# A change to a kernel

A Trainium2 kernel in raw Bass. Each change is traced through the code before it is run; then its result is given, and at the end why.

## The inputs

From the reference program:

~~~python
D_MODEL = 1024
BATCH = 1
SEQ = 256
DEPTH = 2
HEAD_DIM = 64
MEM_LEN = 256
MEM_HEADS = 4
MEM_WIDTH = MEM_HEADS * HEAD_DIM
MIX_WIDTH = D_MODEL
CONV_CH = MIX_WIDTH - MEM_WIDTH
CONV_WIDTH = 31
SWA_Q_HEADS = 12
SWA_KV_HEADS = 4
SWA_GROUP = SWA_Q_HEADS // SWA_KV_HEADS
SWA_Q_WIDTH = SWA_Q_HEADS * HEAD_DIM
SWA_KV_WIDTH = SWA_KV_HEADS * HEAD_DIM
WINDOW = 128
BLOCK = 128
D_FF_DENSE = 2816
N_EXPERTS = 8
TOP_K = 2
D_FF_EXPERT = 3584
N_EVEN = (DEPTH + 1) // 2
N_ODD = DEPTH // 2
RMS_EPS = 1e-6
LN_EPS = 1e-5
ALIBI_MAX_BIAS = 8.0
NEG_INF = -1e30
ROT_DIM = HEAD_DIM // 4
ROPE_THETA = 500000.0
DIL_GROUPS = ((128, 1), (512, 4), (2048, 16))
HEADS_PER_DIL_GROUP = 2
N_HEADS_A = len(DIL_GROUPS) * HEADS_PER_DIL_GROUP
N_HEADS_B = 6
N_HEADS_M = 4
MOBA_BLOCK = 256
MOBA_TOPK = 3
MOBA_Q_CHUNK = 32
N_MEM = 256
D_FF = 4 * D_MODEL
N_BRANCH = 3
WIDTH_A = N_HEADS_A * HEAD_DIM
WIDTH_A_OUT = HEADS_PER_DIL_GROUP * HEAD_DIM
WIDTH_B = N_HEADS_B * HEAD_DIM
def setup_inputs(seed=0):
    out = dict(first_inputs(seed))
    for name, value in second_inputs(seed + 1).items():
        if name != "x":
            out[name + "_2"] = value
    return out
def setup_inputs(seed=0):
    import zlib
    import numpy as np
    out = dict(_drawn_inputs(seed))
    spreads = {}
    factors = {'mem_norm_g': 4.192,
     'mem_k_norm_g': 8.0,
     'cv_memq_norm_g': 8.0,
     'sw_q_norm_g': 3.449,
     'sw_k_norm_g': 3.804,
     'sw_memq_norm_g': 8.0,
     'norm_mix_2': 3.961,
     'norm_mem_2': 8.0}
    for name, (base, spread) in spreads.items():
        noise = np.random.default_rng([zlib.crc32(name.encode()), seed]).standard_normal(out[name].shape)
        drawn = base * np.exp(spread * noise) if base else spread * noise
        out[name] = jnp.asarray(drawn.astype(out[name].dtype))
    for name, factor in factors.items():
        out[name] = (out[name] * factor).astype(out[name].dtype)
    return out
~~~

## The kernel

This version passes the check below. Parts that the changes do not touch are left out, as marked.

~~~python
import numpy as np
import concourse.bass as bass
from concourse import mybir
from contextlib import ExitStack
F32, F32R, I32 = mybir.dt.float32, mybir.dt.float32r, mybir.dt.int32
ACT, ALU, AX = mybir.ActivationFunctionType, mybir.AluOpType, mybir.AxisListType
P = 128
T = 2
S = T * P
D = 1024
KD = D // P
HD = 64
# ... lines 13 to 19 left out
NE, FFE = 8, 3584
KE = FFE // P
FF2 = 4096
TURN = 8
MAXJOB = 2 * TURN + 1
SLOTS = 4
GATHER_AT = 5
DEEP = 7
LOOK = 3
# ... lines 29 to 32 left out
FULL = [2, 2, 2, 2]
PANELS_A = 3 * 4 + 2 + 4 + 8 + (FF1 // 256) * 4 + 2 * (FF1 // 256) + 12 + 8
# ... lines 35 to 44 left out
    at, out = 0, {}
# ... lines 46 to 58 left out
    for i, (at, n) in enumerate(plan):
# ... lines 60 to 70 left out
def pair_stats(stat, i, n):
    lows = stat[:, 96:108] if n > 1 else stat[:, 80 + 4 * (i % 4):84 + 4 * (i % 4)]
    top = stat[:, 108:112] if n > 1 else lows
    c = 112 + 8 * (i % 4)
    return lows, top, stat[:, c:c + 4], stat[:, c + 4:c + 8]
def build(nc, d):
    ctx = ExitStack()
    with ctx:
        cursor = [16512]
        def sb(name, shape, dt, at=None):
            size = int(np.prod(shape[1:])) * 4
            if at is None:
                at = cursor[0]
                cursor[0] += (size + 31) // 32 * 32
            return nc.alloc_sbuf_tensor_at(name, shape, dt, offset=at)
        raw = sb("raw", [P, SLOTS, 1024], F32)
        qkT = sb("qkT", [P, 14, S], F32)
        deep = sb("deep", [P, DEEP, 1024], F32, 16512)
# ... lines 89 to 92 left out
        xhi = sb("xhi", [P, KD, S], F32R)
        xlo = sb("xlo", [P, KD, S], F32R)
        region = cursor[0]
# ... lines 96 to 100 left out
        tokhi = sb("tokhi", [P, T, D], F32R, region + 28672)
        toklo = sb("toklo", [P, T, D], F32R, region + 36864)
# ... lines 103 to 118 left out
        SMX = sb("SMX", [P, TILES_SMX, T, S], F32)
        scratch = SMX[:, :, :, :].rearrange("p a c d -> p (a c d)")
# ... lines 121 to 136 left out
        stat = sb("stat", [P, 160], F32)
        def norm_cols(w, back=0):
            c = 2 * ((w.n["n"] - back) % 4)
            return stat[:, c:c + T]
# ... lines 141 to 148 left out
        n2 = sb("n2", [P, 24], F32)
        jobpos = sb("jobpos", [P, T, MAXJOB], F32, region + 61952)
        jobgate = sb("jobgate", [P, T, MAXJOB], F32, region + 62112)
# ... lines 152 to 159 stand in the diff
            c, m = SM[name]
            return small[:, c + a:c + a + (m if n is None else n)]
        def co(name, a=0, n=None):
            c, m = CO[name]
            return const[:, c + a:c + a + (m if n is None else n)]
        ident = co("ident")
        mask = {k: co(k) for k in ("dist", "win", "dil4", "dil16", "causal")}
        L = [ctx.enter_context(nc.psum_tensor(f"L{i}", [P, 512], F32)) for i in range(4)]
        SC = [ctx.enter_context(nc.psum_tensor(f"SC{i}", [P, 512], F32)) for i in range(2)]
        TB = [ctx.enter_context(nc.psum_tensor(f"TB{i}", [P, 512], F32)) for i in range(2)]
        def sem(name):
            return ctx.enter_context(nc.semaphore(name))
        class Signals:
            def __init__(self, q):
# ... lines 174 to 181 left out
                self.tfree = sem(q + "tfree")
# ... lines 183 to 207 left out
        s_deep = [sem(f"s_deep{i}") for i in range(DEEP)]
# ... lines 209 to 213 left out
        s_pre = sem("s_pre")
# ... lines 215 to 236 left out
        s_frdy = sem("s_frdy")
        s_h = sem("s_h")
# ... lines 239 to 244 stand in the diff
        s_sel = sem("s_sel")
        s_gat = sem("s_gat")
        s_xhi = sem("s_xhi")
        s_xj = sem("s_xj")
# ... lines 249 to 266 left out
        class Walk:
# ... lines 268 to 274 left out
            def at(self, kind, plus=0):
                v = self.n[kind] + plus
                return v if self.it is None else self.it * self.per[kind] + v
# ... lines 278 to 287 left out
            def end(self, kinds):
# ... lines 289 to 297 left out
            def link(self, ins):
                self.need(self.mark(ins))
# ... lines 300 to 318 left out
        def _(e):
# ... lines 320 to 330 left out
            first = 26
            panels(A, lambda i: d["w1"][2 * SLOTS + i], first - 2 * SLOTS, 2 * SLOTS)
            e.wait_ge(A.tdone, 8)
            e.dma_start(mbuf[:, :, :], d["mem2"].rearrange("(t p) n -> p t n", p=P)).then_inc(s_mem2, 16)
            rest = PANELS_A - first
            turns = rest // SLOTS
            with e.Fori(0, turns) as k:
                for i in range(SLOTS):
                    p = first + i
                    e.wait_ge(A.lo, k * SLOTS + (p + 1))
                    e.dma_start(raw[:, p % SLOTS, :], d["w1"][bass.ds(k * SLOTS + p, 1)].rearrange("a p n -> p (a n)")
                                ).then_inc(A.raw[p % SLOTS], 16)
# ... lines 343 to 357 stand in the diff
                    expert = e.value_load(tab[0:1, bass.ds(it * TURN + (x + 1), 1)], min_val=0, max_val=NE - 1)
                    for p in range(DEEP, PANELS_M):
                        expert_panel(expert, p, p % DEEP, it * (TURN * PANELS_M) + (x * PANELS_M + p - DEEP + split))
                    follower = e.value_load(tab[0:1, bass.ds(it * TURN + (x + 2), 1)], min_val=0, max_val=NE - 1)
                    for i in range(DEEP):
                        expert_panel(follower, i, i, it * (TURN * PANELS_M) + ((x + 1) * PANELS_M - DEEP + split + i))
            for i in range(DEEP):
                e.wait_ge(s_deep[i], turns * (TURN * 16 * PANELS_M // DEEP) + 16)
# ... lines 366 to 378 left out
        def _(e):
            e.memset(halfneg[:, :], -0.5).then_inc(s_lnp, 1)
            e.wait_ge(s_lnp, 1)
            def power(ready, v, src, n, done):
                e.wait_ge(ready, v)
                e.tensor_tensor(src, src, halfneg[:, 0:1].to_broadcast([P, n]), ALU.pow).then_inc(done, 1)
# ... lines 385 to 430 left out
        def _(e):
            act = nc.scalar.activation
            def split_to(w, target):
                while w.split < target:
                    p = w.split
                    w.split += 1
                    slots, loaded, first = w.ring
                    depth = len(loaded)
                    slot, base = (p - first) % depth, 16 * ((p - first) // depth + 1)
                    e.wait_ge(loaded[slot], base if w.it is None else w.it * (16 * w.per["p"] // depth) + base)
                    q = p + 1
                    e.wait_ge(w.s.used, q if w.it is None else w.it * w.per["p"] + q)
                    act(whi[:, p % SLOTS, :], slots[:, slot, :], ACT.Copy).then_inc(w.s.hi, 1)
# ... lines 444 to 500 left out
            def attention(w, pairs, slots, out=output_bank, between=None, parts=False):
                plan = score_slots(slots)
                def exps(i):
                    n, causal, sinks, _ = pairs[i]
                    at = plan[i][0]
                    _, top, den, sunk = pair_stats(stat, i, n)
# ... lines 507 to 559 left out
            e.wait_ge(s_pre, 1)
            act(stat[:, 8:9], u[:, 0, 0:1], ACT.Square)
            e.wait_ge(s_in[2], 16)
            act(junk[:, 0, :], h[:, 0, :], ACT.Square, accum_out=norm_cols(w)[:, 0:1]).then_inc(w.s.nss, 1)
# ... lines 564 to 566 left out
            act(hn[:, 1, :], h[:, 1, :], ACT.Copy, scale=norm_cols(w, 1)[:, 1:2]).then_inc(s_xr, 1)
# ... lines 568 to 642 left out
            turned_late(w, lambda k: sp("swn", k, 1))
# ... lines 644 to 648 left out
            head_rows(w, [(qkT[:, 2 * i:2 * i + 2, :], 2, sp("swq")) for i in range(3)]
                      + [(qkT[:, 6:8, :], 2, sp("swk")), (qkT[:, 8:10, :], 2, sp("swmq"))])
            attention(w, [(1, True, SWA_PAIRS[i], i) for i in range(6)] + [(1, False, None, 6 + i) for i in range(2)],
                      SLOTS_SWA)
# ... lines 653 to 658 stand in the diff
            e.wait_ge(w.s.nr, w.n["n"])
# ... lines 660 to 669 stand in the diff
                i.then_inc(s_xhi, 1)
            def hidden_hi(c):
                e.wait_ge(w.s.tdone, w.at("t", 1))
                bank = TB[w.n["t"] % 2][:, :].rearrange("p (a s) -> p a s", s=P)
# ... lines 674 to 684 stand in the diff
                    for c in range(FFE // 256):
                        chunk(w, 4, last)
                        complete(w)
                        g = w.n["g"] - 1
                        e.wait_ge(s_act, it * (TURN * 14) + (x * 14 + FF1 // 256 + max(c - 1, 0)))
                        act(sg[:, c % 2, 0:256], L[2 * (g % 2)][:, 0:256], ACT.Silu).then_inc(s_silu, 1)
# ... lines 691 to 694 left out
                            act(selT[:, :, 0:HD], TB[w.n["t"] % 2][:, 0:S].rearrange("p (t s) -> p t s", t=T)[:, :, 0:HD],
                                ACT.Copy).then_inc(w.s.thi, 1)
                            w.n["t"] += 1
# ... lines 698 to 705 stand in the diff
                        chunk(w, KE // 2, last)
                        complete(w)
                        g = w.n["g"] - 1
                        act(outhi[:, c, :], L[2 * (g % 2)][:, :], ACT.Copy).then_inc(s_oh, 1)
                w.end("pgt")
            w.after(turns)
            w = Walk(e, B, B.va)
            for l in range(2):
                w.layer(l)
                last = 2 * PANELS_B
                split_to(w, LOOK)
                e.wait_ge(s_par, l + 1)
                turned(w, lambda k: n2[:, k:k + 1], chi)
                e.wait_ge(s_h, turns * (2 * TURN) + 8)
# ... lines 720 to 813 left out
                for c in range(8):
# ... lines 815 to 819 left out
                    for b in range(2):
# ... lines 821 to 823 left out
                        act(sg[:, b, :], L[2 * (g % 2) + b][:, :], ACT.Relu).then_inc(s_r2, 1)
# ... lines 825 to 839 left out
        def _(e):
            v = nc.vector
            def split_to(w, target):
                while w.split < target:
                    p = w.split
                    w.split += 1
                    q = p + 1
                    slots, loaded, first = w.ring
                    e.wait_ge(w.s.hi, q if w.it is None else w.it * w.per["p"] + q)
                    v.tensor_tensor(wlo[:, p % SLOTS, :], slots[:, (p - first) % len(loaded), :], whi[:, p % SLOTS, :].bitcast(F32),
                                    ALU.subtract).then_inc(w.s.lo, 1)
# ... lines 851 to 863 left out
            def mean_square(w):
                e.wait_ge(w.s.nss, w.at("n", 1))
                v.tensor_scalar(norm_cols(w), norm_cols(w), 1.0 / D, EPS, ALU.mult, ALU.add).then_inc(w.s.nms, 1)
# ... lines 867 to 879 left out
            def turned_group(w, q, gain, out=None):
# ... lines 881 to 888 left out
                i.then_inc(w.s.tfree, 1)
# ... lines 890 to 917 left out
            def turned_heads(w, groups):
                for dst, n, scale in groups:
                    e.wait_ge(w.s.thi, w.at("t", 1))
                    bank = TB[w.n["t"] % 2][:, 0:n * S].rearrange("p (a s) -> p a s", s=S)
                    v.tensor_scalar(dst[:, :, P:S], bank[:, :, P:S], scale, None, ALU.mult).then_inc(w.s.tfree, 1)
# ... lines 923 to 932 left out
            def attention(w, pairs, slots, out=output_bank, scored=None, between=None, parts=False):
# ... lines 934 to 937 left out
                def scores(i, part=None):
# ... lines 939 to 941 left out
                    lows, top, _, _ = pair_stats(stat, i, n)
# ... lines 943 to 1023 left out
            e.drain().then_inc(A.tfree, 2)
            e.drain().then_inc(A.sfree, 4)
            e.drain().then_inc(A.ofree, 2)
            v.memset(u[:, :, 0:PAD], 0.0).then_inc(s_pre, 1)
            v.memset(zeros[:, :], 0.0)
            last = PANELS_A
            e.wait_ge(s_x1, 16)
            w.link(v.tensor_tensor_reduce(out=junk[:, 1, :], in0=h[:, 1, :], in1=h[:, 1, :], op0=ALU.mult, op1=ALU.add,
                                          scale=1.0, scalar=0.0, accum_out=norm_cols(w)[:, 1:2]))
# ... lines 1033 to 1036 left out
            v.tensor_scalar(hn[:, 0, :], h[:, 0, :], norm_cols(w, 1)[:, 0:1], None, ALU.mult).then_inc(s_xr, 1)
            e.wait_ge(s_in[0], 16)
            e.wait_ge(s_in[1], 16)
# ... lines 1040 to 1048 stand in the diff
                    split_to(w, q + 2)
            marks, ends = [None, None], [None] * 3
            w.taps = 0
            def taps(n):
                for i in range(w.taps, w.taps + n):
                    c, tap, f = i // (2 * TAPS_V), i // 2 % TAPS_V, i % 2
                    k = 2 * c + f
                    tapw = sp("dww", k * TAPS + tap, 1)
                    if tap == 0:
                        ins = v.tensor_scalar(cacc[:, k, :], u[:, k, 0:S], tapw, sp("dwb", k, 1), ALU.mult, ALU.add)
# ... lines 1059 to 1081 left out
            def add_taps(c):
                e.wait_ge(s_tap, c + 1)
                w.need(ends[c])
                v.tensor_tensor(cacc[:, 2 * c:2 * c + 2, :], SC[c % 2][:, :].rearrange("p (a s) -> p a s", s=S),
                                cacc[:, 2 * c:2 * c + 2, :], ALU.add).then_inc(s_conv, 1)
# ... lines 1087 to 1126 left out
            for c in range(3):
                v.scalar_tensor_tensor(cacc[:, 2 * c:2 * c + 2, :], TB[0][:, 0:S].unsqueeze(1).to_broadcast([P, 2, S]),
                                       -1.0 / CONV, cacc[:, 2 * c:2 * c + 2, :], ALU.mult, ALU.add).then_inc(s_cen, 1)
# ... lines 1130 to 1132 left out
            v.tensor_scalar(stat[:, 8:8 + T], TB[1][:, S:S + T], 1.0 / CONV, LN_EPS, ALU.mult, ALU.add).then_inc(s_ln, 1)
# ... lines 1134 to 1139 left out
            for c in range(3):
                v.tensor_tensor(cacc[:, 2 * c:2 * c + 2, :], cacc[:, 2 * c:2 * c + 2, :],
                                TB[1][:, 0:S].unsqueeze(1).to_broadcast([P, 2, S]), ALU.mult).then_inc(s_lsc, 1)
            def lows(c):
                e.wait_ge(s_lhi, c + 1)
                v.tensor_tensor(clo[:, 2 * c:2 * c + 2, :], cacc[:, 2 * c:2 * c + 2, :],
                                chi[:, 2 * c:2 * c + 2, :].bitcast(F32), ALU.subtract).then_inc(s_llo, 1)
# ... lines 1147 to 1173 left out
            for c in range(FF1 // 256):
# ... lines 1175 to 1186 left out
                v.tensor_tensor(flo[:, 2 * c:2 * c + 2, :], x.rearrange("p (a s) -> p a s", s=S),
                                fhi[:, 2 * c:2 * c + 2, :].bitcast(F32), ALU.subtract).then_inc(s_frdy, 1)
# ... lines 1189 to 1210 left out
            head_rows(w, [(qkT[:, 2 * i:2 * i + 2, :], 2, sp("swq")) for i in range(3)]
                      + [(qkT[:, 6:8, :], 2, sp("swk")), (qkT[:, 8:10, :], 2, sp("swmq"))])
# ... lines 1213 to 1216 left out
                          for i in range(6)]
                      + [([plain], False, [BIG, BIG], False, 6 + i) for i in range(2)], SLOTS_SWA)
            add_rows(w, chunk(w, 4, last), 0, s_h)
            turned_early(w, lambda k: sp("swf", k, 1))
            add_rows(w, chunk(w, 4, last), 1, s_h)
            mean_square(w)
            for q in range(2, 4):
                turned_group(w, q, lambda k: sp("swf", k, 1))
            for x in (outhi, outlo):
                for c in range(2):
                    i = v.tensor_scalar(x[:, c, :], co("dist"), 0.0, None, ALU.mult)
            i.then_inc(s_ol, 1)
# ... lines 1229 to 1246 stand in the diff
            other, own = lg.unsqueeze(2).to_broadcast(pairs), lg.unsqueeze(3).to_broadcast(pairs)
            w.link(v.tensor_tensor(gt, other, own, ALU.is_gt))
            w.link(v.tensor_tensor(eq, other, own, ALU.is_equal))
            w.link(v.tensor_tensor(eq, eq, low.unsqueeze(1).to_broadcast(pairs), ALU.mult))
            w.link(v.tensor_tensor(gt, gt, eq, ALU.add))
# ... lines 1252 to 1311 stand in the diff
                    i = v.tensor_scalar(sel[:, t, :], co("iota"), jobcur[:, 0, t:t + 1], None, ALU.is_equal)
                i.then_inc(s_sel, 1)
            def gathered_lo(q):
# ... lines 1315 to 1322 stand in the diff
                v.tensor_tensor(mlo[:, 2 * c:2 * c + 4, :], bank, mhi[:, 2 * c:2 * c + 4, :].bitcast(F32), ALU.subtract
                                ).then_inc(w.s.tfree, 1)
                w.n["t"] += 1
            def add_scattered(c, it, x):
                e.wait_ge(s_scat, it * (2 * TURN) + (2 * x + c + 1))
                for t in range(T):
                    x = h[:, t, c * 512:(c + 1) * 512]
# ... lines 1330 to 1341 stand in the diff
                    for c in range(FFE // 256):
                        banks = chunk(w, 4, last)
                        e.wait_ge(s_silu, it * (TURN * 14) + (x * 14 + FF1 // 256 + c + 1))
                        y = sg[:, c % 2, 0:256]
                        v.tensor_tensor(hn[:, c // 2 % 2, c % 2 * 256:c % 2 * 256 + 256], y, banks[0][:, 256:512], ALU.mult).then_inc(s_act, 1)
                        e.wait_ge(s_act, it * (TURN * 14) + (x * 14 + FF1 // 256 + c + 1))
# ... lines 1348 to 1352 left out
                        if c == 3:
                            e.wait_ge(w.s.thi, w.at("t", 1))
                            v.tensor_copy(selT[:, :, HD:P], TB[w.n["t"] % 2][:, 0:S].rearrange("p (t s) -> p t s", t=T)[:, :, HD:P]
                                          ).then_inc(w.s.tfree, 1)
                            w.n["t"] += 1
                            e.wait_ge(s_h, it * (TURN * 2) + (x * 2 + 8))
# ... lines 1359 to 1363 left out
                    for q in range(4):
                        split_to(w, w.n["p"] + GATHER_AT + SLOTS + q + 1)
                        e.wait_ge(s_xhi, it * (TURN * 4) + (x * 4 + 6 + q // 2 * 2))
                        gathered_lo(q)
                    for c in range(2):
                        banks = chunk(w, KE // 2, last)
                        e.wait_ge(s_oh, it * (TURN * 2) + (x * 2 + c + 1))
                        v.tensor_tensor(outlo[:, c, :], banks[0][:, :], outhi[:, c, :].bitcast(F32), ALU.subtract
                                        ).then_inc(s_ol, 1)
                        e.wait_ge(s_ol, it * (TURN * 2) + (x * 2 + c + 3))
# ... lines 1374 to 1380 left out
            e.drain().then_inc(B.tfree, 2)
# ... lines 1382 to 1385 left out
            for l in range(2):
# ... lines 1387 to 1511 left out
                for c in range(8):
# ... lines 1513 to 1520 left out
                    for b in range(2):
# ... lines 1522 to 1524 left out
                        v.tensor_tensor(flo[:, k:k + 2, :], sg[:, b, :].rearrange("p (a s) -> p a s", s=S),
                                        fhi[:, k:k + 2, :].bitcast(F32), ALU.subtract).then_inc(s_l2, 1)
# ... lines 1527 to 1544 left out
            for t in range(T):
# ... lines 1546 to 1556 left out
                v.tensor_scalar(mean, mean, 1.0 / D, EPS, ALU.mult, ALU.add).then_inc(s_var, 1)
# ... lines 1558 to 1561 left out
        def _(e):
            mm, tr = nc.tensor.matmul, nc.tensor.transpose
            def chunk_tokens(w, lhi, llo, panels, ntok=T, width=512, k0=0, before=None, pitch=512):
                e.wait_ge(w.s.free, w.at("g", 1))
                g, k, n = w.n["g"], k0, sum(panels)
                for step, tiles in enumerate(panels):
                    if before is not None:
                        before(step)
                    e.wait_ge(w.s.lo, w.at("p", 1 + SLOTS))
                    slot = w.n["p"] % SLOTS
                    for kk in range(tiles):
                        cols = slice(kk * pitch, kk * pitch + width)
                        for t in range(ntok):
                            row = slice(t * P, (t + 1) * P)
                            for q, (x, y) in enumerate(((lhi, whi), (lhi, wlo), (llo, whi))):
                                i = mm(L[2 * (g % 2) + t][:, 0:width], x[:, k, row], y[:, slot, cols],
                                       start=(k == k0 and q == 0), stop=(k == k0 + n - 1 and q == 2))
                        k += 1
                    i.then_inc(w.s.used, 1)
                    w.n["p"] += 1
                w.n["g"] += 1
            def chunk_rows(w, lhi, llo, n, done):
                e.wait_ge(w.s.free, w.at("g", 1))
                g, first = w.n["g"], n - SLOTS
                def panel(step, t):
# ... lines 1587 to 1593 left out
                for step in range(first):
                    e.wait_ge(w.s.lo, w.at("p", 1 + SLOTS))
                    panel(step, 0)
                    panel(step, 1).then_inc(w.s.used, 1)
# ... lines 1598 to 1628 left out
            def warm(n, bank):
                for i in range(n):
                    mm(bank[:, 0:S], ident, const[:, 0:S], start=True, stop=True)
            def turn(w, tiles):
                e.wait_ge(w.s.tfree, w.at("t", 1))
# ... lines 1634 to 1640 left out
            def turn_rows(w, src, ready):
# ... lines 1642 to 1644 left out
                def before(panel):
                    if panel == 1:
                        turn_group(w, src, 3)
                    e.wait_ge(w.s.tfree, w.at("t", max(panel - 1, 0)))
                return before
            def early(w, src, ready):
                def before(panel):
# ... lines 1652 to 1655 left out
            def late(w, src, ready):
                def before(panel):
                    if panel == 0:
                        e.wait_ge(w.s.tfree, w.at("t", 2))
# ... lines 1660 to 1663 left out
                    if panel >= 2:
                        e.wait_ge(w.s.tfree, w.at("t", panel - 1))
# ... lines 1666 to 1673 left out
            def turn_heads(w, groups):
                e.wait_ge(w.s.tfree, w.at("t", 2))
# ... lines 1676 to 1786 left out
            e.wait_ge(w.s.tfree, w.at("t", 2))
            ones = co("ones")
# ... lines 1789 to 1852 left out
            chunk_tokens(w, fhi, flo, [2] * (FF1 // 256), before=lambda i: e.wait_ge(s_frdy, i + 1))
            chunk_tokens(w, fhi, flo, [2] * (FF1 // 256), before=early(w, h, (s_h, 3)))
            rows = late(w, h, (s_h, 4))
            for c in range(3):
                chunk_tokens(w, xhi, xlo, FULL, before=rows if c == 0 else None)
# ... lines 1858 to 1864 left out
                                                                    1024 + (2 * (p // 3) + x + 1) * HD])], True)
            placed = attention(w, [window_pair(p) for p in range(6)] + mem_pairs(8), SLOTS_SWA)
# ... lines 1867 to 1897 stand in the diff
                    out = SC[k // 4][:, (k % 4) * P:(k % 4 + 1) * P]
                    for t in range(T):
# ... lines 1900 to 1923 stand in the diff
                            turn(w, [(t * P, sel[:, t, :].bitcast(F32)) for t in range(T)])
                        if c == 1:
                            e.wait_ge(s_ol, it * (TURN * 2) + (x * 2 + 2))
                            scatter(0)
                        if c == 2:
                            e.wait_ge(s_h, it * (TURN * 2) + (x * 2 + 7))
                            scatter(1)
                    def hidden_ready(i):
                        if i == 0:
                            e.wait_ge(w.s.tfree, w.at("t", 1))
                        if i == 3:
                            turn_hidden(FFE // 256 - 1)
                        if i == GATHER_AT:
                            e.wait_ge(s_h, it * (TURN * 2) + (x * 2 + 8))
                            gather(it * TURN + (x + 2))
                        if i == 10:
                            e.wait_ge(w.s.tfree, w.at("t", 1))
                        if i == 12:
                            e.wait_ge(w.s.tfree, w.at("t", 2))
                    chunk_tokens(w, mhi, mlo, [2] * (KE // 2), ntok=1, before=hidden_ready)
# ... lines 1944 to 1950 stand in the diff
            e.wait_ge(s_res, 4)
            e.drain().then_inc(B.used, SLOTS)
# ... lines 1953 to 1955 left out
            for l in range(2):
# ... lines 1957 to 1959 left out
                def entry(panel):
                    rows(panel)
                    if panel == 3:
                        e.wait_ge(w.s.tfree, w.at("t", 1))
# ... lines 1964 to 1979 left out
                def gate(bank, step):
# ... lines 1981 to 1995 left out
                e.wait_ge(w.s.tfree, w.at("t", 2))
# ... lines 1997 to 2106 left out
def paired(a, b):
    k, n = a.shape
    both = np.stack([x.reshape(k // 256, 2, P, n // 256, 256).transpose(3, 0, 2, 1, 4) for x in (a, b)], axis=4)
# ... lines 2110 to 2112 left out
def constants():
# ... lines 2114 to 2124 left out
    wide = lambda v: np.broadcast_to(v.reshape(1, -1), (P, v.size))
    c = dict(
        ident=np.eye(P), tri=(i[:, None] < i[None, :]), ones=np.ones((P, P)), iota=wide(i),
# ... lines 2128 to 2134 left out
def kernel(**a):
# ... lines 2136 to 2157 left out
    parts = dict(
# ... lines 2159 to 2165 left out
        router=a["sw_router"][0].reshape(KD, P, NE).transpose(1, 0, 2).reshape(P, KD * NE),
# ... lines 2167 to 2177 left out
~~~

## The check

Each version is built for the chip and then run in the instruction-level simulator with its race detector on. The run must end, and the outputs must be finite and agree with the reference within bounds. A version can fail by a data race, a semaphore race, a deadlock, NaN or inf, wrong values, a read of memory that it has not written, or a refusal by the build. The simulator fills memory that was never written with NaN and refuses most reads of bytes that still belong to an earlier tile. The race detector takes semaphore waits and drains, with what follows from them, as order. Queue order serves between TensorE's matmuls and transposes, except in the row-tile case below; on another engine it does not order a compute instruction's write after an earlier compute instruction's read, whatever the distance. It also counts as data races, when nothing orders them, two engines on one PSUM bank and 32-partition quadrant, reads included; two matmuls from different row tiles of one tiling mode into one bank and quadrant; and two Pool instructions in which different Q7 cores both read or both write the same 16 partitions, the cores being counted from each operand's start partition. A wait on an engine's compute instruction covers its earlier compute instructions. Most reads of SBUF or PSUM bytes last written under another tensor's name are refused, padding included.

## Change 1, to the kernel above

~~~diff
--- before.py
+++ after.py
@@ -152,8 +152,7 @@
         jobcur = sb("jobcur", [P, 2, T], F32)
         sel = sb("sel", [P, T, P], F32R, region + 53248)
         selT = sb("selT", [P, T, P], F32R, region + 54272)
-        rhi = sb("rhi", [P, KD * NE], F32R, region + 61440)
-        rlo = sb("rlo", [P, KD * NE], F32R, region + 61696)
+        rr = sb("rr", [P, KD, 2, NE], F32R, region + 61440)
         tab = sb("tab", [1, 1 + MAXJOB], I32)
         assert cursor[0] <= 229344, cursor[0]
         def sp(name, a=0, n=None):
@@ -239,6 +238,7 @@
         s_tok = sem("s_tok")
         s_tokl = sem("s_tokl")
         s_rt = sem("s_rt")
+        s_lgt = sem("s_lgt")
         s_rv = sem("s_rv")
         s_ra = sem("s_ra")
         s_tab = sem("s_tab")
@@ -343,15 +343,14 @@
             done = first + turns * SLOTS
             panels(A, lambda i: d["w1"][done + i], PANELS_A - done, done)
             hout = d["out"].rearrange("(t p) n -> p t n", p=P)
-            e.wait_ge(s_tab, 1)
-            turns = e.value_load(tab[0:1, 0:1], min_val=1, max_val=2)
             def expert_panel(expert, panel, slot, split):
                 e.wait_ge(A.lo, split)
                 e.dma_start(deep[:, slot, :], d["wm"][bass.ds(expert * PANELS_M + panel, 1)].rearrange("a p n -> p (a n)")
                             ).then_inc(s_deep[slot], 16)
-            expert = e.value_load(tab[0:1, 1:2], min_val=0, max_val=NE - 1)
             for i in range(DEEP):
-                expert_panel(expert, i, i, PANELS_A + SLOTS)
+                expert_panel(0, i, i, PANELS_A + SLOTS)
+            e.wait_ge(s_tab, 1)
+            turns = e.value_load(tab[0:1, 0:1], min_val=1, max_val=2)
             split = PANELS_A + SLOTS + 1
             with e.Fori(0, turns) as it:
                 for x in range(TURN):
@@ -653,6 +652,8 @@
             chunk(w, 4, last)
             turned_early(w, lambda k: sp("swf", k, 1))
             chunk(w, 4, last)
+            w.ring = (deep, s_deep, PANELS_A)
+            split_to(w, w.n["p"] + 2)
             squares(w, h, (s_h, 6))
             for q in range(2, 4):
                 turned_group(w, q, lambda k: sp("swf", k, 1))
@@ -660,10 +661,7 @@
             for t in range(T):
                 i = act(tokhi[:, t, :], h[:, t, :], ACT.Copy, scale=norm_cols(w, 1)[:, t:t + 1])
             i.then_inc(s_tok, 1)
-            e.wait_ge(s_rv, 2)
-            act(stat[:, 128:144], stat[:, 128:144], ACT.Exp).then_inc(s_ra, 1)
-            e.wait_ge(s_tab, 1)
-            turns = e.value_load(tab[0:1, 0:1], min_val=1, max_val=2)
+            split_to(w, w.n["p"] + LOOK)
             def gathered_hi(q):
                 for k in (2 * q, 2 * q + 1):
                     i = act(xhi[:, k, 0:P], SC[k // 4][:, (k % 4) * P:(k % 4 + 1) * P], ACT.Copy, scale=sp("swf", k, 1))
@@ -674,11 +672,13 @@
                 act(mhi[:, 2 * c:2 * c + 4, :], bank, ACT.Copy).then_inc(w.s.thi, 1)
                 w.n["t"] += 1
             last = 1 << 30
-            e.wait_ge(s_gat, 1)
             for q in range(4):
+                e.wait_ge(s_gat, q // 2 + 1)
                 gathered_hi(q)
-            w.ring = (deep, s_deep, PANELS_A)
-            split_to(w, w.n["p"] + LOOK)
+            e.wait_ge(s_rv, 2)
+            act(stat[:, 128:144], stat[:, 128:144], ACT.Exp).then_inc(s_ra, 1)
+            e.wait_ge(s_tab, 1)
+            turns = e.value_load(tab[0:1, 0:1], min_val=1, max_val=2)
             with e.Fori(0, turns) as it:
                 w.loop(it, PER_TURN)
                 for x in range(TURN):
@@ -698,8 +698,8 @@
                     split_to(w, w.n["p"] + 6)
                     hidden_hi(FFE // 256 - 2)
                     split_to(w, w.n["p"] + GATHER_AT + SLOTS)
-                    e.wait_ge(s_gat, it * TURN + (x + 2))
                     for q in range(4):
+                        e.wait_ge(s_gat, it * (TURN * 2) + (x * 2 + 3 + q // 2))
                         gathered_hi(q)
                         split_to(w, w.n["p"] + GATHER_AT + SLOTS + q + 1)
                     for c in range(2):
@@ -1040,9 +1040,10 @@
             v.tensor_scalar(nsink[:, :], sp("sinks"), -1.0, None, ALU.mult)
             for name in ("cvq", "swq", "swmq"):
                 v.tensor_scalar(sp(name), sp(name), HD ** -0.5, None, ALU.mult).then_inc(s_pre, 1)
-            v.tensor_copy(rhi[:, :], sp("router")).then_inc(s_pre, 1)
+            router = sp("router").rearrange("p (k n) -> p k n", n=NE)
+            v.tensor_copy(rr[:, :, 0, :], router).then_inc(s_pre, 1)
             e.wait_ge(s_pre, 5)
-            v.tensor_tensor(rlo[:, :], sp("router"), rhi[:, :].bitcast(F32), ALU.subtract).then_inc(s_pre, 1)
+            v.tensor_tensor(rr[:, :, 1, :], router, rr[:, :, 0, :].bitcast(F32), ALU.subtract).then_inc(s_pre, 1)
             for q in range(4):
                 turned_group(w, q, lambda k: sp("cvn", k, 1))
                 if q < 2:
@@ -1229,18 +1230,23 @@
             v.tensor_scalar(selT[:, :, :].rearrange("p t n -> p (t n)"), co("dist", 0, S), 0.0, None, ALU.mult
                             ).then_inc(s_ol, 1)
             v.memset(jobcur[:, 1, :], 0.0)
+            def token_low(t):
+                v.scalar_tensor_tensor(toklo[:, t, :], h[:, t, :], norm_cols(w, 1)[:, t:t + 1],
+                                       tokhi[:, t, :].bitcast(F32), ALU.mult, ALU.subtract).then_inc(s_tokl, 1)
+            R = scratch
+            least = R[:, 336:344]
+            v.memset(least[:, 1:NE], 0.5)
+            v.memset(least[:, 0:1], -1.0)
+            lg = R[:, 0:16].rearrange("p (t n) -> p t n", t=T)
+            stack, lgT = R[:, 16:24], R[0:16, 768:1024]
+            v.tensor_tensor(stack, co("ident", 0, NE), co("ident", NE, NE), ALU.add)
+            e.wait_ge(s_rt, 1)
+            v.tensor_copy(lgT, SC[0][0:16, 0:S]).then_inc(s_lgt, 1)
             e.wait_ge(s_tok, 1)
-            for t in range(T):
-                i = v.scalar_tensor_tensor(toklo[:, t, :], h[:, t, :], norm_cols(w, 1)[:, t:t + 1],
-                                           tokhi[:, t, :].bitcast(F32), ALU.mult, ALU.subtract)
-            i.then_inc(s_tokl, 1)
-            R = scratch
-            lg = R[:, 0:16].rearrange("p (t n) -> p t n", t=T)
-            e.wait_ge(s_rt, 1)
-            w.link(v.tensor_tensor(lg, SC[0][:, 0:16].rearrange("p (t n) -> p t n", t=T),
+            token_low(0)
+            e.wait_ge(s_rt, 2)
+            w.link(v.tensor_tensor(lg, SC[1][:, 0:16].rearrange("p (t n) -> p t n", t=T),
                                    norm_cols(w, 1).unsqueeze(2).to_broadcast([P, T, NE]), ALU.mult))
-            top = R[:, 16:18]
-            w.link(v.tensor_reduce(top, lg, axis=AX.X, op=ALU.max))
             pairs = [P, T, NE, NE]
             gt, eq = (R[:, c:c + 128].rearrange("p (t a b) -> p t a b", t=T, b=NE) for c in (64, 192))
             low = co("low").rearrange("p (a b) -> p a b", b=NE)
@@ -1252,60 +1258,61 @@
             w.link(v.reduce_sum(R[:, 24:40].rearrange("p (t n) -> p t n", t=T), gt, axis=AX.X))
             chosen = R[:, 40:56]
             v.tensor_scalar(chosen, R[:, 24:40], 1.5, None, ALU.is_lt).then_inc(s_rv, 1)
-            gate = stat[:, 128:144]
-            gates_t = gate.rearrange("p (t n) -> p t n", t=T)
-            v.tensor_tensor(gates_t, lg, top.unsqueeze(2).to_broadcast([P, T, NE]), ALU.subtract).then_inc(s_rv, 1)
+            token_low(1)
             e.wait_ge(s_rv, 1)
-            e.wait_ge(s_ra, 1)
-            w.link(v.tensor_tensor(gate, gate, chosen, ALU.mult))
-            w.link(v.reduce_sum(R[:, 18:20], gate.rearrange("p (t n) -> p t n", t=T), axis=AX.X))
-            w.link(v.reciprocal(R[:, 18:20], R[:, 18:20]))
-            w.link(v.tensor_tensor(gates_t, gates_t, R[:, 18:20].unsqueeze(2).to_broadcast([P, T, NE]), ALU.mult))
-            e.wait_ge(s_rt, 2)
-            pos = R[:, 320:336]
-            cnt = R[:, 336:344]
-            w.link(v.tensor_scalar(pos, SC[1][:, 0:16], 1000.0, None, ALU.add))
-            w.link(v.tensor_tensor(pos, pos, chosen, ALU.mult))
-            w.link(v.tensor_scalar(pos, pos, -999.0, None, ALU.add))
-            w.link(v.tensor_copy(cnt, SC[1][:, 16:24]))
-            nj, more, first, end = R[:, 344:352], R[:, 352:360], R[:, 360:368], R[:, 368:376]
-            w.link(v.tensor_scalar(nj, cnt, 0.5, None, ALU.is_gt))
-            w.link(v.tensor_scalar(more, cnt, P + 0.5, None, ALU.is_gt))
-            w.link(v.tensor_tensor(nj, nj, more, ALU.add))
+            e.wait_ge(s_rt, 3)
+            w.link(v.scalar_tensor_tensor(jobcur[:, 0, :], L[1][:, 0:16].rearrange("p (t n) -> p t n", t=T)[:, :, 0], 1.0,
+                                          chosen.rearrange("p (t n) -> p t n", t=T)[:, :, 0], ALU.add, ALU.mult))
+            for t in range(T):
+                i = v.tensor_scalar(sel[:, t, :], co("iota"), 1.0, jobcur[:, 0, t:t + 1], ALU.add, ALU.is_equal)
+            i.then_inc(s_sel, 1)
+            cnt = L[1][:, 16:24]
+            nj, first, end = R[:, 344:352], R[:, 360:368], R[:, 368:376]
+            w.link(v.tensor_tensor(nj, cnt, least, ALU.is_gt))
+            w.link(v.scalar_tensor_tensor(nj, cnt, P + 0.5, nj, ALU.is_gt, ALU.add))
             before = R[:, 384:448].rearrange("p (a b) -> p a b", b=NE)
             w.link(v.tensor_tensor(before, nj.unsqueeze(1).to_broadcast([P, NE, NE]), low, ALU.mult))
             w.link(v.reduce_sum(first, before, axis=AX.X))
             w.link(v.tensor_tensor(end, first, nj, ALU.add))
             wide = [P, MAXJOB, NE]
             jobs_c = co("iota", 0, MAXJOB).unsqueeze(2).to_broadcast(wide)
-            exps_c = co("iota", 0, NE).unsqueeze(1).to_broadcast(wide)
             whose = R[:, 448:584].rearrange("p (a b) -> p a b", b=NE)
             tmp = R[:, 584:720].rearrange("p (a b) -> p a b", b=NE)
             off = R[:, 720:737]
-            w.link(v.tensor_tensor(whose, jobs_c, first.unsqueeze(1).to_broadcast(wide), ALU.is_ge))
-            w.link(v.tensor_tensor(tmp, jobs_c, end.unsqueeze(1).to_broadcast(wide), ALU.is_lt))
-            w.link(v.tensor_tensor(whose, whose, tmp, ALU.mult))
-            w.link(v.tensor_tensor(tmp, jobs_c, first.unsqueeze(1).to_broadcast(wide), ALU.subtract))
-            w.link(v.tensor_tensor(tmp, tmp, whose, ALU.mult))
-            w.link(v.reduce_sum(off, tmp, axis=AX.X))
-            w.link(v.tensor_scalar(off, off, float(P), 1.0, ALU.mult, ALU.add))
-            all_jobs = [P, T, MAXJOB, NE]
-            both = R[:, 768:1040].rearrange("p (t a b) -> p t a b", t=T, b=NE)
-            whose_t = whose.unsqueeze(1).to_broadcast(all_jobs)
-            pos_t = pos.rearrange("p (t n) -> p t n", t=T)
-            w.link(v.tensor_tensor(both, whose_t, pos_t.unsqueeze(2).to_broadcast(all_jobs), ALU.mult))
-            w.link(v.reduce_sum(jobpos[:, :, :], both, axis=AX.X))
-            w.link(v.tensor_tensor(jobpos[:, :, :], jobpos[:, :, :], off.unsqueeze(1).to_broadcast([P, T, MAXJOB]),
-                                   ALU.subtract))
-            w.link(v.tensor_tensor(both, whose_t, gates_t.unsqueeze(2).to_broadcast(all_jobs), ALU.mult))
-            w.link(v.reduce_sum(jobgate[:, :, :], both, axis=AX.X))
-            w.link(v.tensor_tensor(tmp, whose, exps_c, ALU.mult))
-            w.link(v.reduce_sum(R[:, 1042:1042 + MAXJOB], tmp, axis=AX.X))
-            w.link(v.reduce_sum(R[:, 1040:1041], nj, axis=AX.X))
-            w.link(v.tensor_scalar(R[:, 1041:1042], R[:, 1040:1041], TURN + 0.5, 1.0, ALU.is_gt, ALU.add))
+            w.link(v.tensor_tensor(tmp[:, :, 0:NE - 1], jobs_c[:, :, 0:NE - 1],
+                                   end.unsqueeze(1).to_broadcast(wide)[:, :, 0:NE - 1], ALU.is_ge))
+            v.tensor_scalar(R[:, 1041:1042], end[:, NE - 1:NE], TURN + 0.5, 1.0, ALU.is_gt, ALU.add)
+            w.link(v.reduce_sum(R[:, 1042:1042 + MAXJOB], tmp[:, :, 0:NE - 1], axis=AX.X))
             v.tensor_copy(tab[0:1, :], R[0:1, 1041:1042 + MAXJOB]).then_inc(s_tab, 1)
-            e.wait_ge(s_tab, 1)
-            turns = e.value_load(tab[0:1, 0:1], min_val=1, max_val=2)
+            top = R[:, 16:18]
+            w.link(v.tensor_reduce(top, lg, axis=AX.X, op=ALU.max))
+            gate = stat[:, 128:144]
+            gates_t = gate.rearrange("p (t n) -> p t n", t=T)
+            v.tensor_tensor(gates_t, lg, top.unsqueeze(2).to_broadcast([P, T, NE]), ALU.subtract).then_inc(s_rv, 1)
+            def job_tables():
+                pos = R[:, 320:336]
+                w.link(v.scalar_tensor_tensor(pos, L[1][:, 0:16], 1000.0, chosen, ALU.add, ALU.mult))
+                w.link(v.tensor_tensor(tmp, jobs_c, first.unsqueeze(1).to_broadcast(wide), ALU.subtract))
+                w.link(v.tensor_tensor(whose, tmp, nj.unsqueeze(1).to_broadcast(wide), ALU.is_lt))
+                w.link(v.scalar_tensor_tensor(whose, tmp, 0.0, whose, ALU.is_ge, ALU.mult))
+                w.link(v.tensor_tensor(tmp, tmp, whose, ALU.mult))
+                w.link(v.reduce_sum(off, tmp, axis=AX.X))
+                w.link(v.tensor_scalar(off, off, float(P), 1000.0, ALU.mult, ALU.add))
+                all_jobs = [P, T, MAXJOB, NE]
+                both = R[:, 768:1040].rearrange("p (t a b) -> p t a b", t=T, b=NE)
+                whose_t = whose.unsqueeze(1).to_broadcast(all_jobs)
+                pos_t = pos.rearrange("p (t n) -> p t n", t=T)
+                w.link(v.tensor_tensor(both, whose_t, pos_t.unsqueeze(2).to_broadcast(all_jobs), ALU.mult))
+                w.link(v.reduce_sum(jobpos[:, :, :], both, axis=AX.X))
+                w.link(v.tensor_tensor(jobpos[:, :, :], jobpos[:, :, :], off.unsqueeze(1).to_broadcast([P, T, MAXJOB]),
+                                       ALU.subtract))
+                e.wait_ge(s_ra, 1)
+                w.link(v.tensor_tensor(gate, gate, chosen, ALU.mult))
+                w.link(v.reduce_sum(R[:, 18:20], gates_t, axis=AX.X))
+                w.link(v.reciprocal(R[:, 18:20], R[:, 18:20]))
+                w.link(v.tensor_tensor(gates_t, gates_t, R[:, 18:20].unsqueeze(2).to_broadcast([P, T, NE]), ALU.mult))
+                w.link(v.tensor_tensor(both, whose_t, gates_t.unsqueeze(2).to_broadcast(all_jobs), ALU.mult))
+                w.link(v.reduce_sum(jobgate[:, :, :], both, axis=AX.X))
             def select(position):
                 w.link(v.tensor_copy(jobcur[:, 0, :], position))
                 for t in range(T):
@@ -1315,8 +1322,7 @@
                 for k in (2 * q, 2 * q + 1):
                     i = v.scalar_tensor_tensor(xlo[:, k, 0:P], SC[k // 4][:, (k % 4) * P:(k % 4 + 1) * P],
                                                sp("swf", k, 1), xhi[:, k, 0:P].bitcast(F32), ALU.mult, ALU.subtract)
-                if q == 3:
-                    i.then_inc(s_xj, 1)
+                i.then_inc(s_xj, 1)
             def hidden_lo(c):
                 e.wait_ge(w.s.thi, w.at("t", 1))
                 bank = TB[w.n["t"] % 2][:, :].rearrange("p (a s) -> p a s", s=P)
@@ -1330,12 +1336,13 @@
                     i = v.scalar_tensor_tensor(x, SC[t][:, :], jobcur[:, 1, t:t + 1], x, ALU.mult, ALU.add)
                 i.then_inc(s_h, 1)
             last = 1 << 30
-            select(jobpos[:, :, 0])
             for q in range(4):
                 e.wait_ge(s_xhi, 2 + q // 2 * 2)
                 gathered_lo(q)
-            w.ring = (deep, s_deep, PANELS_A)
             split_to(w, w.n["p"] + LOOK)
+            job_tables()
+            e.wait_ge(s_tab, 1)
+            turns = e.value_load(tab[0:1, 0:1], min_val=1, max_val=2)
             with e.Fori(0, turns) as it:
                 w.loop(it, PER_TURN)
                 for x in range(TURN):
@@ -1867,31 +1874,39 @@
             chunk_tokens(w, chi, clo, FULL, before=lambda i: placed(2 * i + 1))
             chunk_tokens(w, chi, clo, FULL, before=early(w, h, (s_h, 5)))
             idle = L[2 * (w.n["g"] % 2)]
+            def logits(begin, end):
+                for k in range(begin, end):
+                    mm(SC[0][0:2 * NE, 0:S], rr[:, k].rearrange("p a n -> p (a n)"), xhi[:, k, :],
+                       start=(k == 0), stop=False, skip_group_check=True)
+                    i = mm(SC[0][0:NE, 0:S], rr[:, k, 0], xlo[:, k, :], start=False, stop=(k == KD - 1),
+                           skip_group_check=True)
+                return i
+            e.wait_ge(s_pre, 6)
+            e.wait_ge(w.s.tfree, w.at("t", 2))
+            logits(0, KD // 2)
             warm(4, idle)
             e.wait_ge(s_h, 6)
             for q in range(2, 4):
                 turn_group(w, h, q)
             warm(7, idle)
             e.wait_ge(w.s.tfree, w.at("t", 2))
-            e.wait_ge(s_pre, 6)
+            logits(KD // 2, KD).then_inc(s_rt, 1)
+            warm(1, idle)
+            e.wait_ge(s_lgt, 1)
             for t in range(T):
-                for k in range(KD):
-                    for q, (x, y) in enumerate(((xhi, rhi), (xhi, rlo), (xlo, rhi))):
-                        i = mm(SC[0][:, t * NE:(t + 1) * NE], x[:, k, t * P:(t + 1) * P], y[:, k * NE:(k + 1) * NE],
-                               start=(k == 0 and q == 0), stop=(k == KD - 1 and q == 2))
+                i = mm(SC[1][:, t * NE:(t + 1) * NE], scratch[0:16, 768 + t * P:768 + (t + 1) * P], scratch[0:16, 16:24],
+                       start=True, stop=True)
             i.then_inc(s_rt, 1)
             warm(5, idle)
             e.wait_ge(s_rv, 1)
             tri = co("tri")
             pick = [scratch[:, 40 + 8 * t:48 + 8 * t] for t in range(T)]
-            mm(SC[1][:, 0:8], tri, pick[0], start=True, stop=True)
-            mm(SC[1][:, 8:16], co("ones"), pick[0], start=True, stop=False)
-            mm(SC[1][:, 8:16], tri, pick[1], start=False, stop=True)
-            mm(SC[1][:, 16:24], co("ones"), pick[0], start=True, stop=False)
-            mm(SC[1][:, 16:24], co("ones"), pick[1], start=False, stop=True).then_inc(s_rt, 1)
-            warm(22, idle)
-            e.wait_ge(s_tab, 1)
-            turns = e.value_load(tab[0:1, 0:1], min_val=1, max_val=2)
+            mm(L[1][:, 0:8], tri, pick[0], start=True, stop=True)
+            mm(L[1][:, 8:16], co("ones"), pick[0], start=True, stop=False)
+            mm(L[1][:, 8:16], tri, pick[1], start=False, stop=True)
+            mm(L[1][:, 16:24], co("ones"), pick[0], start=True, stop=False)
+            mm(L[1][:, 16:24], co("ones"), pick[1], start=False, stop=True).then_inc(s_rt, 1)
+            warm(4, idle)
             def gather(n):
                 e.wait_ge(s_sel, n)
                 for k in range(KD):
@@ -1900,24 +1915,27 @@
                         for q, x in enumerate((tokhi, toklo)):
                             i = mm(out, x[:, t, k * P:(k + 1) * P], sel[:, t, :], start=(t == 0 and q == 0),
                                    stop=(t == 1 and q == 1))
-                i.then_inc(s_gat, 1)
+                    if k % 4 == 3:
+                        i.then_inc(s_gat, 1)
             def scatter(c):
                 for t in range(T):
                     for q, y in enumerate((outhi, outlo)):
                         i = mm(SC[t][:, :], selT[:, t, :], y[:, c, :], start=(q == 0), stop=(q == 1))
                 i.then_inc(s_scat, 1)
-            e.wait_ge(s_tokl, 1)
+            e.wait_ge(s_tokl, 2)
             gather(1)
-            warm(9, idle)
+            e.wait_ge(s_tab, 1)
+            turns = e.value_load(tab[0:1, 0:1], min_val=1, max_val=2)
             with e.Fori(0, turns) as it:
                 w.loop(it, PER_TURN)
                 for x in range(TURN):
-                    e.wait_ge(s_xj, it * TURN + (x + 1))
+                    def gathered(panel):
+                        e.wait_ge(s_xj, it * (TURN * 4) + (x * 4 + panel + 1))
                     def turn_hidden(c):
                         e.wait_ge(s_act, it * (TURN * 14) + (x * 14 + FF1 // 256 + c + 1))
                         turn(w, [(kk * P, hn[:, c // 2 % 2, kk * P:(kk + 1) * P]) for kk in range(4)])
                     for c in range(FFE // 256):
-                        chunk_tokens(w, xhi, xlo, FULL, ntok=1)
+                        chunk_tokens(w, xhi, xlo, FULL, ntok=1, before=gathered if c == 0 else None)
                         if c >= 2 and c % 2 == 0:
                             turn_hidden(c - 1)
                         if c == 3:
@@ -1944,7 +1962,7 @@
                     chunk_tokens(w, mhi, mlo, [2] * (KE // 2), ntok=1)
                 w.end("pgt")
             e.wait_ge(s_ol, turns * (2 * TURN) + 2)
-            e.wait_ge(s_xj, turns * TURN + 1)
+            e.wait_ge(s_xj, turns * (TURN * 4) + 4)
             scatter(0)
             e.wait_ge(s_h, turns * (2 * TURN) + 7)
             scatter(1)
~~~

### Trace

1. The hunks, in order.
- Allocation: `rhi` (64 floats, region+61440) and `rlo` (region+61696) become `rr` [P, 8, 2, 8], 128 floats = 512 bytes at region+61440.
- New semaphore `s_lgt`.
- DMA queue: the first DEEP panels load expert 0 before `s_tab`; `turns` is read after them.
- ScalarE: `w.ring` and two `split_to` calls move earlier; Exp and `value_load` move after the gather; `s_gat` is waited in halves, in and before the loop.
- VectorE: router split into `rr`; logits through a transposed `lgT`; early `sel` for job 0; a shortened job table; `job_tables()` after the gather; `s_xj` on every q.
- TensorE: `logits` in two halves into SC[0], a stack product into SC[1], counts into L[1], `s_gat` twice per gather, `s_xj` waits per panel.

2. `rr` space: 61440+512 = 61952, where `jobpos` starts. `jobpos` takes 2·17·4 = 136 bytes to 62088, below 62112. The old pair filled the same 512 bytes, so nothing grows.

3. Router writes: `rr[:, :, 0, :]` is written with a `s_pre` increment. The count before it is 1 (memset) + 3 = 4, so this makes 5, and `wait_ge(s_pre, 5)` precedes the subtract, which makes 6. TensorE waits `s_pre` 6. Both halves are written under the name `rr` before any read.

4. Does expert 0 always own job 0? `least` is -1.0 at column 0 and 0.5 elsewhere, so `nj[0]` = (cnt>-1)+(cnt>128.5) is at least 1. Job 0 is therefore expert 0, even with no tokens. Total jobs: 512 assignments over 8 experts, each nj ≤ 2. Extra jobs need more than 128 tokens: at most three such experts, so nj sums to at most 11, inside 17 with 1..2 turns. An empty expert 0 selects nothing, so its sel is zero and it contributes zeros.

5. The table: for job j, the number of experts e in 0..6 with end[e] ≤ j. Job 0: end[0] ≥ 1, so 0. Beyond the last job, all seven real ends count, giving 7, within NE-1; the old form gave 0. Does a spare job then add anything? `whose` is 0 past `end`, since tmp = j-first ≥ nj for every e, so gate and pos are 0. In `job_tables`, `off` = 0·128+1000, so jobpos = 0-1000 = -1000, matching no iota. For a chosen token, pos = (rank+1000)·1; first job: rank+1000-1000 = rank. Second: minus 128. For unchosen, 0-1000 = -1000. Old: rank+1-1 equals rank, unchosen -999. Equal in meaning.
`R[:, 1041]` uses `end[:, 7]`, the total. `v.tensor_scalar` there is unlinked, but the following linked `reduce_sum` is a later instruction on the same queue, and a wait on it covers earlier ones. `tensor_copy` to `tab` then reads 1041..1058: 18 entries, tab has 18.

6. Early sel: `jobcur[:,0,t]` = (rank+1)·chosen; `iota+1 == jobcur`. Unchosen gives 0, never iota+1 ≥ 1; rank ≥128 gives ≥129, no match. `chosen[..., 0]` is expert 0, and L[1][:, 0] and [:, 8] likewise under the [t, n] view. Operand 1.0 with a pointer scalar second is legal. The memset of `jobcur[:, 1, :]` touches other columns. `s_sel` becomes 1 here; the loop's own `select` gives 2 onward, as before, with `gather(it*TURN + x + 2)`.

7. Do the `least`, `stack` and `lgT` bytes hold? `least` 336–343, `stack` 16–23, `lgT` 768–1023 on 16 partitions. The `scratch` is SMX; its prior readers are attention products, closed by the chunk whose `add_rows` VectorE waited for (`s_h` 5, 6), as `R` writes needed before. `stack` = ident[:, 0:8]+ident[:, 8:16]: row r is one at r and r-8, so product with `lgT` slice sums row n (hi+lo first stationary half) and row n+8. Row order: `rr[:, k]` flattened has hi at 0..7 and lo at 8..15, right. The stack write has no wait; `lgT` copy's `s_lgt` increment follows it, and a wait on the copy covers it. `least` memsets likewise precede linked instructions before `nj`.
 `top` = R[:,16:18] overwrites `stack` after the TensorE read: VectorE had waited `s_rt` 2. R[:, 24:40] is separate. `both` 768–1039 overwrites `lgT`, also after `s_rt` 2. R[:,18:20] inside stack too, likewise.

8. dtypes: `mm(SC[1], scratch[0:16,...], scratch[0:16,16:24])` is F32 by F32. `rr` and `xhi` are both F32R. K = 16 rows: both operands start at partition 0, output 128 partitions. The `logits` output is 16 or 8 partitions of quadrant 0.

9. Accumulation flags in SC[0]: k=0's first matmul has start over 256 columns and 16 partitions, one quadrant; then `rr[:, k, 0]` accumulates rows 0..7 from xlo. The has_written bits on trn2 are per quadrant and column, so an 8-row matmul after adds. Rows 8–15 get no matmul with stop of their own; every matmul here has `skip_group_check`, and last_mm has no effect by the Trainium skill's PSUM page. Between the halves, warm writes `idle`, another bank; the `turn_group` writes TB.

10. `logits(0, 4)` waits `tfree` for `w.at("t", 2)`. With n_t groups issued, and initial drain 2, tfree ≥ n_t+2 means every issued turn group was freed. Chunks 0–3 of xhi/xlo come from groups 0 and 1; the VectorE increment of tfree is on the xlo instruction, which waits for xhi. `early` issues groups 0, 1 in the lines left out, as `turned_early` pairs with range(2, 4) afterwards. So the first half has its data. The second wait covers groups 2, 3.

11. Is SC[0] free at `logits(0)`? Last users were attention scores; `placed` chunks depend on them, and the residual's readiness through groups 0 and 1, freed by VectorE after `add_rows(…, 0, s_h)`, comes after VectorE and ScalarE attention work. SC[1] is written after `s_lgt`, later still.

12. L[1] with `idle` = L[2*(g%2)]: is L[1] free? The attention rows chunk outputs for t=0 and t=1 use L[0..1] and L[2..3]. The last two `w.g` chunks used both; `add_rows` for the later one gives `s_h` 6, and TensorE waited 6. So both pairs were read out. Could `idle` be L[0], with L[1] distinct: different banks. If `idle` is L[2], also distinct. VectorE reads of L[1] continue in `job_tables` (`pos` reads L[1][:, 0:16]). The loop's first `chunk_tokens(..., ntok=1)` writes only L[2*(g%2)+0], i.e. L[0] or L[2], never L[1]. Loop chunks are all ntok=1, so L[1] is untouched until after the loop. `warm(4, idle)` and warm inside step order are on TensorE queue.
 `free` counts: unaffected.

13. Gather into SC[0] and SC[1] at `gather(1)`: VectorE's read of SC[0] (`lgT`) and SC[1] (lg) finish before `s_sel` 1, which follows linked instructions. tokhi is waited via `s_tokl` 2: `token_low(0)` then `token_low(1)`, each incrementing. `token_low(1)` follows `s_tok` 1. Closed.
 In gather, out for k uses SC[k//4]; increment at k=3 and 7. ScalarE in `q` 0,1 waits `s_gat` 1 and reads SC[0] while TensorE writes SC[1]: distinct banks. q 2,3 wait 2.
 VectorE `gathered_lo(q)` waits `s_xhi` 2 + q//2*2: 2 for q 0,1 and 4 for q 2,3. These count one per q; q=0 increments to 1, q=1 to 2. ScalarE reads of SC[0] finish before VectorE reads. No same-bank overlap: after s_xhi 2 ScalarE turns to SC[1].

14. xhi being overwritten by `gathered_hi`: does TensorE still read xhi in `logits`? The `s_gat` increments follow logits in the TensorE queue, and ScalarE waits for them. xlo writes come after `s_xhi`, same chain.
 In the loop: gather at GATHER_AT waits `s_h` for x*2+8, the scatter adds on SC. The xhi readers, the 14 chunks, precede it.

15. Loop `s_gat`: prologue leaves 2. Turn x=0, q=0 waits 3, q=2 waits 4: matches. x=7: 17, 18; it=1 adds 16. `s_xj`: prologue 4; x=0 panel 0..3 waits 1..4; x=7 waits 29..32; final wait turns·32+4 equals the total. Panel p of FULL covers k=2p, 2p+1, matching q. Do `xhi` and `xlo` of q precede? xlo depends on xhi. But the gather in turn x writes SC[0] — the prior read is closed by TensorE's `s_h` waits, as scatter used the same banks after `gathered_lo`. scatter(0) in c==1 now follows chunk c=0, whose four panels waited s_xj 4. So SC is free; the tail waits explicitly.

16. Ring and splits: ScalarE's `w.ring = (deep, …)` precedes `split_to(w, w.n["p"]+2)`. Is w.n["p"] equal to PANELS_A there? The two chunks preceding are the last A panels, so yes; earlier splits under `last = PANELS_A` reached it. ScalarE splits 2, then LOOK. VectorE's split uses `w.ring`, whose assignment in VectorE was removed: `w.ring = (deep, s_deep, PANELS_A)` is deleted in the last VectorE hunk and no VectorE hunk adds one.17. Could anything else set VectorE's ring? ScalarE and VectorE each build their own `Walk(e, …)`, and the old code assigned `w.ring` in both the ScalarE and the VectorE body, so it belongs to the instance. The constructor is left out, but the diff shows every changed line, and no VectorE line replaces the deleted one. VectorE's `split_to` reads `slots, loaded, first = w.ring` and so keeps the previous panel ring, which on the printed DMA lines is `raw` with slot `p % SLOTS`.

18. Followed to the bytes: `deep` is placed at 16512, the offset of `raw`, the first allocation. FF1 // 256 = 11 if the 14-per-turn pattern's companion is 2816, so PANELS_A = 26+44+22+20 = 112 and 112 % 4 = 0. VectorE's first expert split, p = 112, reads `raw[:, 0, :]`; those bytes were just written by the DMA as `deep[:, 0, :]`. ScalarE waited `s_deep[0]` before its copy, and VectorE waits `w.s.hi`, so order exists, but the read is under the name `raw` of bytes last written as `deep`, which the check refuses. Were it let through, p = 116 would subtract slot 0 against a `whi` from `deep` slot 4, giving wrong low parts and a read unordered against later refills.

19. The early DMA: slots 4–6 lie over `qkT`. It waits `A.lo` at PANELS_A+SLOTS; the last split needs the first output chunk consumed, which needs every `placed` pair, so attention's `qkT` reads are over. Closed.

20. The forecast: reordering, counts and PSUM sharing hold up. The lost VectorE ring is met on every schedule at the first expert panel, as a refused read of another tensor's bytes, ahead of wrong values. The remaining doubt is the unseen `Walk` constructor.

Verdict before the run: it reads memory that it has not written, or goes out of bounds (chance of passing: 9 in 100).

### Result

The version read memory that it had not written, or went out of bounds.

~~~text
RuntimeError: Attempt to read data for sbuf tensor raw_49 (id: 6) accessed memory that's potentially conflicting with
  - deep_51 (line 85, 
~~~

## Trying a fix

Steps 16 to 18 found this fault: `raw_49` is the tensor that VectorE's `split_to` reads, `deep_51` the one that owns the bytes. "line 85" belongs to the `deep_51` entry, which is cut. VectorE needs its own `w.ring` before its first expert split.

~~~diff
--- before.py
+++ after.py
@@ -1340,4 +1340,5 @@
                 e.wait_ge(s_xhi, 2 + q // 2 * 2)
                 gathered_lo(q)
+            w.ring = (deep, s_deep, PANELS_A)
             split_to(w, w.n["p"] + LOOK)
             job_tables()
~~~

VectorE now takes expert panels from `deep`, in the slot that ScalarE copied to `whi`, both before and inside the loop. The line adds no wait, increment or allocation, and all earlier VectorE splits stop at `last = PANELS_A`, so they keep `raw`. The remaining risk lies in what the refused read hid: the values that come of the logits group and the shortened job table, and the left-out loop lines. The counts traced agree, so a pass is likely. Chance of passing: 85 in 100.

The patched version passed the check.

The run confirms that restoring VectorE's ring cures the fault; the patched version was not run on a chip. Nothing of the change is lost: ScalarE's early `+ 2` split stays, and VectorE's first expert split comes after `gathered_lo` as before. The assignment could stand anywhere after the last `add_rows` and before that split. The forecast's "all earlier VectorE splits stop at `last = PANELS_A`" rests partly on the left-out body of `chunk`.

## Why change 1 failed

The rule that decides is the check's own: most reads of bytes last written under another tensor's name are refused. VectorE's `split_to` passed in the starting kernel because its own assignment of the ring ran before the first expert split; ScalarE's sets only ScalarE's walk.

A chip would likely be harmed too (not run): with four slots against `DEEP = 7`, from the fifth expert panel on VectorE at most panels subtracts a `whi` made from another slot than the one it reads, so `wlo` is wrong, by the code's arithmetic.

The trace in hindsight. Step 16 decided it by finding the deleted VectorE assignment, and step 18 followed it to the refused read. Two false steps, neither of which matters to the verdict: step 1 says "two `split_to` calls move earlier" on ScalarE; one moves (the `LOOK` split) and the `+ 2` split is new. Step 5 sets the old unchosen value -999 beside the new -1000; -999 was `pos` before `off` was taken away, and the old `jobpos` for the first job was -1000 too. Two more sentences are loosely worded, with no effect on the verdict. In step 3, VectorE's subtract reads the high half of `rr` before the low half is written; only TensorE's reads follow both. In step 12, by `L[2 * (g % 2) + t]` the parity of the chunk picks the pair of banks, and `t` picks the bank within the pair. Recounted and holding: 26+44+22+20 = 112 if `FF1` is 2816, at most 11 jobs, `s_gat` 17 and 18, `s_xj` 29 to 32. Steps 16 to 18 rested on the left-out `Walk` constructor, `FF1` and initial ring; the result settles that VectorE still held `raw`. The pass of the patched version settles for the checker the doubts of steps 9, 11, 12 and 19 on SC[0], L[1] and the early DMA.

To carry over. When a change moves or deletes an assignment of per-engine builder state such as `w.ring`, check that every engine whose old assignment was deleted received a new one before its next use, especially where two tensors share an address.
